# A change to a kernel

A Trainium2 kernel in raw Bass. Each change is traced through the code before it is run; then its result is given, and at the end why.

## The inputs

From the reference program:

~~~python
D_MODEL = 1024
BATCH = 1
SEQ = 256
DEPTH = 2
ATT_HEADS = 4
D_ATT = D_MODEL // 2
ATT_DV = D_ATT // ATT_HEADS
ATT_DK = ATT_DV // 2
CC_CH = D_MODEL // 4
CC_GROUPS = 4
CC_K = 31
SC_CH = D_MODEL // 4
SC_K = 3
D_MIX = D_ATT + CC_CH + SC_CH
Q_COLS = ATT_HEADS * 2 * ATT_DK
K_COLS = ATT_HEADS * 2 * ATT_DK
V_COLS = ATT_HEADS * ATT_DV
CC_COLS = 2 * CC_CH
SC_COLS = 3 * SC_CH
D_IN = Q_COLS + K_COLS + V_COLS + CC_COLS + SC_COLS
D_FF = ((8 * D_MODEL // 3 + 255) // 256) * 256
MEM_LEN = 256
XA_HEADS = 4
XA_HD = D_MODEL // XA_HEADS
Q_BLOCK = 128
EPS = 1e-6
kernel_name = "hymba_style_diffattn_conformer_shortconv_hybrid"
_drawn_inputs = setup_inputs
def setup_inputs(seed: int = 0) -> dict:
    key = jax.random.key(seed)
    ks = iter(jax.random.split(key, 40))
    def nrm(shape, scale):
        return jax.random.normal(next(ks), shape, jnp.float32) * scale
    def gain(shape):
        return 1.0 + nrm(shape, 0.02)
    L, D, F = DEPTH, D_MODEL, D_FF
    return {
        "x": nrm((BATCH, SEQ, D), 1.0),
        "mem": nrm((BATCH, MEM_LEN, D), 1.0),
        "ffn1_norm": gain((L, D)),
        "ffn1_w_gate": nrm((L, D, F), D ** -0.5),
        "ffn1_w_up": nrm((L, D, F), D ** -0.5),
        "ffn1_w_down": nrm((L, F, D), F ** -0.5),
        "mix_norm": gain((L, D)),
        "w_in": nrm((L, D, D_IN), D ** -0.5),
        "lam_q1": nrm((L, ATT_DK), 0.1),
        "lam_k1": nrm((L, ATT_DK), 0.1),
        "lam_q2": nrm((L, ATT_DK), 0.1),
        "lam_k2": nrm((L, ATT_DK), 0.1),
        "diff_subln": gain((L, ATT_DV)),
        "cc_dw": nrm((L, CC_K, CC_CH), CC_K ** -0.5),
        "cc_dw_b": nrm((L, CC_CH), 0.01),
        "cc_ln_g": gain((L, CC_CH)),
        "cc_ln_b": nrm((L, CC_CH), 0.01),
        "sc_dw": nrm((L, SC_K, SC_CH), SC_K ** -0.5),
        "w_out": nrm((L, D_MIX, D), D_MIX ** -0.5),
        "xa_norm": gain((L, D)),
        "mem_norm": gain((L, D)),
        "xa_wq": nrm((L, D, XA_HEADS * XA_HD), D ** -0.5),
        "xa_wkv": nrm((L, D, 2 * XA_HEADS * XA_HD), D ** -0.5),
        "xa_wo": nrm((L, XA_HEADS * XA_HD, D), D ** -0.5),
        "ffn2_norm": gain((L, D)),
        "ffn2_w_gate": nrm((L, D, F), D ** -0.5),
        "ffn2_w_up": nrm((L, D, F), D ** -0.5),
        "ffn2_w_down": nrm((L, F, D), F ** -0.5),
        "final_norm": gain((D,)),
    }
def setup_inputs(seed=0):
    import zlib
    import numpy as np
    out = dict(_drawn_inputs(seed))
    spreads = {}
    factors = {'ffn1_norm': 3.739,
     'lam_q1': 3.103,
     'lam_k2': 2.801,
     'diff_subln': 4.854,
     'cc_dw_b': 7.347,
     'cc_ln_g': 6.607,
     'cc_ln_b': 8.0,
     'xa_norm': 8.0,
     'mem_norm': 8.0,
     'ffn2_norm': 6.05,
     'final_norm': 2.745}
    for name, (base, spread) in spreads.items():
        noise = np.random.default_rng([zlib.crc32(name.encode()), seed]).standard_normal(out[name].shape)
        drawn = base * np.exp(spread * noise) if base else spread * noise
        out[name] = __import__('jax').numpy.asarray(drawn.astype(out[name].dtype))
    for name, factor in factors.items():
        out[name] = (out[name] * factor).astype(out[name].dtype)
    return out
~~~

## The kernel

This version passes the check below. Parts that the changes do not touch are left out, as marked.

~~~python
from contextlib import ExitStack
import concourse.bass as bass
from concourse import mybir
F32 = mybir.dt.float32
F32R = mybir.dt.float32r
BF16 = mybir.dt.bfloat16
ALU = mybir.AluOpType
ACT = mybir.ActivationFunctionType
AX_X = mybir.AxisListType.X
P = 128
EPS = 1e-6
NORMS = ("ffn1_norm", "mix_norm", "xa_norm", "ffn2_norm", "mem_norm")
D, T, L, F = 1024, 256, 2, 2816
HEADS, DK, DV = 4, 64, 128
CC, KC, KS = 256, 31, 3
XH, XD = 4, 256
KD = D // P
TT = T // P
N = 512
CF = N // 2
STEPS = F // CF
# ... lines 22 to 28 stand in the diff
B_IN = B_FFN1 + FFN_BLOCKS
B_KV = B_IN + 11
B_OUT = B_KV + 8
B_Q = B_OUT + 4
B_O = B_Q + 4
B_FFN2 = B_O + 4
# ... lines 35 to 58 left out
        self.sem, self.order, self.n, self.next = sem, {e: i for i, e in enumerate(events)}, len(events), 0
        assert len(self.order) == self.n
    def one(self, event):
        assert self.order[event] == self.next % self.n, event
        self.next += 1
        return 1
    def at(self, layer, event):
        return layer * self.n + self.order[event] + 1
def hymba_kernel(nc, x_d, mem_d, memT_d, w_d, par_d, const_d, fin_d, out_d):
    ctx = ExitStack()
    with ctx:
        def sb(name, shape, dt=F32):
            return ctx.enter_context(nc.sbuf_tensor(name, shape, dt))
        def sem(name):
            return ctx.enter_context(nc.semaphore(name))
        def signals(name, events):
            return Signals(sem(name), events)
# ... lines 76 to 85 left out
        const = sb("const", [P, NCONST])
        ident = const[:, K_ID:K_ID + P]
        mean_w = const[:, K_MEAN:K_MEAN + P]
# ... lines 89 to 97 stand in the diff
        nrinv = sb("nrinv", [P, TT])
        ssm = sb("ssm", [P, TT])
        rmem = sb("rmem", [P, TT])
        junk = sb("junk", [P, D], BF16)
        zqk = sb("zqk", [P, 2, TT, N])
        qkT = sb("qkT", [P, 2 * HEADS, T])
# ... lines 104 to 107 left out
        gbc = sb("gbc", [P, TT, N])
        gch = sb("gch", [P, TT, CC])
        sig = sb("sig", [P, TT, CC])
        u_pad = sb("u_pad", [P, 2, KC - 1 + T])
        s_pad = sb("s_pad", [P, 2, KS - 1 + T])
        gbT = sb("gbT", [P, 2, T])
        on_sb = sb("on_sb", [P, TT, HEADS, DV])
        acc = sb("acc", [P, 2, T])
# ... lines 116 to 122 stand in the diff
        probT = sb("probT", [P, 2, 2, P])
        o_sb = gch[:, :, :].rearrange("p t c -> p (t c)").rearrange("p (h d) -> p h d", h=HEADS)
        sg = sig
        h_sb = u_sb
        kx = sb("kx", [P, TT, D])
        m_raw = kx[:, :, :].rearrange("p t n -> p (t n)").rearrange("p (k m) -> p k m", k=KD)
        vx = sb("vx", [P, TT, D])
        kxT = sb("kxT", [P, KD, T])
        e_x = e_sb[:, :, 0, :]
        o_x = s_sb
        mx = sb("mx", [P, 2])
        nmx = sb("nmx", [P, 2, 2])
        den = sb("den", [P, 2, 2])
        rden = sb("rden", [P, 2])
        sso = sb("sso", [P, TT, HEADS])
        varo = sb("varo", [P, TT, HEADS])
        ro = sb("ro", [P, TT, HEADS])
        lam2 = sb("lam2", [P, 2])
        elam = sb("elam", [P, 2])
        lam = sb("lam", [P, 1])
        gsub = sb("gsub", [P, 1])
        fing = gbc[:, :, :].rearrange("p t n -> p (t n)")
        y = vx
        G = [ctx.enter_context(nc.psum_tensor(f"G{i}", [P, N], F32)) for i in range(4)]
        DB = [ctx.enter_context(nc.psum_tensor(f"D{i}", [P, N], F32)) for i in range(4)]
        s_x = [sem("x_loaded0"), sem("x_loaded1")]
# ... lines 149 to 160 left out
        s_rmem = sem("rmem_ready")
        s_ssm = sem("ssm_ready")
        s_xup = sem("x_updated")
# ... lines 164 to 173 left out
        s_hlo = sem("hT_lo_ready")
        s_gained = sem("x_times_final_gain")
# ... lines 176 to 192 stand in the diff
            + ["sso1", "on1", "oT0", "oT1"])
        att_pool = signals("att_pool", ["ro0", "ro1"])
        def steps(*parts):
            return [f"{name}{s + d}" for s in range(10) for name, d in parts if 0 <= s + d < 8]
        xa_pe = signals("xa_pe", ["hqT0", "S0"] + steps(("pT", 0), ("S", 1), ("pv", -1), ("oT", -2)) + ["hqT1"])
        xa_act = signals("xa_act", ["hq0", "hqT0", "exp0", "hq1"] + steps(("pT", 0), ("exp", 1), ("o", -1), ("oT", -2))
                         + ["hqT1"])
        xa_dve = signals("xa_dve", ["max0"] + steps(("rden", 0), ("max", 1), ("oT", -2)))
        for s_ in (xa_pe, xa_act):
            order = sorted(s_.order, key=s_.order.get)
# ... lines 203 to 209 stand in the diff
        SCALE = DK ** -0.5
        XSCALE = XD ** -0.5
        SLOPES = [2.0 ** (-8.0 * (h + 1) / HEADS) for h in range(HEADS)]
        def width(i):
            return (PIECES[i][1] - PIECES[i][0]) * N if i < len(PIECES) else BLOCK
# ... lines 215 to 230 left out
        def _(sp):
# ... lines 232 to 236 left out
            with sp.Fori(0, L) as l:
# ... lines 238 to 242 left out
                sp.dma_start(vx[:, :, :], mem_d.rearrange("(t p) n -> p t n", p=P)).then_inc(s_mem, 16)
# ... lines 244 to 248 left out
                sp.wait_ge(s_fin[t], 1)
                sp.dma_start(out_d[tok(t), :], y[:, t, :]).then_inc(s_out, 16)
# ... lines 251 to 275 stand in the diff
                last.then_inc(s_rinv, 1)
            product = kxT[:, 0:2, :]
            def taps(out, src, weights_at, n, ks, event):
                table = par[:, weights_at:weights_at + 2 * n].rearrange("p (c j) -> p c j", c=2)
                for j in ks:
                    w = table[:, :, j:j + 1].to_broadcast([P, 2, T])
                    last = nc.gpsimd.tensor_tensor(out if j == ks[0] else product, src[:, :, j:j + T], w, ALU.mult)
                    if j != ks[0]:
                        pool.drain()
                        last = nc.gpsimd.tensor_tensor(out, out, product, ALU.add)
                    if event is not None and j == ks[-1]:
                        last.then_inc(conv_pool.sem, conv_pool.one(event))
                    pool.drain()
            with pool.Fori(0, L) as l:
# ... lines 290 to 296 stand in the diff
                taps(acc_end, u_pad, C_CCW, KC, range(TAPS_V, KC), "acc")
                pool.wait_ge(conv_act.sem, conv_act.at(l, "gbT"))
                taps(accs[:, :, :], s_pad, C_SCW, KS, range(KS), None)
                nc.gpsimd.tensor_tensor(accs[:, :, :], accs[:, :, :], gbT[:, :, :], ALU.mult
# ... lines 301 to 307 stand in the diff
            norm(L, 0)
        @block.scalar
        def _(act):
            A = nc.scalar.activation
            def split(l, i, j=0):
                act.wait_ge(s_blk, l * NB + 2 * SLOTS * j + i + 1)
                s, W = i % SLOTS, width(i)
                act.wait_ge(w_in[s], 16 * (l * ROUNDS + 2 * j + i // SLOTS + 1))
                A(w_hi[:, s, 0:W], w_raw[:, s, 0:W], ACT.Copy).then_inc(s_hi, 1)
            def norm_start(l, phase, splits):
                for k in range(KD):
                    if k in splits:
                        split(l, splits[k])
                    act.wait_ge(s_xT, l * 32 + phase * 8 + k + 1)
                    if k >= 6:
                        act.wait_ge(s_alo, l * 32 + phase * 8 + k - 1)
                    A(a_hi[:, k, :], xT(k), ACT.Copy, scale=gain(NORMS[phase], k)).then_inc(s_ahi, 1)
# ... lines 325 to 333 stand in the diff
                act.wait_ge(s_blk, SLOTS + l * NB + (B_FFN1, B_FFN2)[f] + 6 * j + (3 * c + 1 if c else 2))
                for t in range(TT):
                    A(sg[:, t, :], G[2 * (c % 2) + t][:, 0:CF], ACT.Silu, scale=rinv[:, t:t + 1]
# ... lines 337 to 341 left out
            def memory_hi(l):
                act.wait_ge(s_mraw, 16 * l + 16)
                for k in range(KD):
                    last = A(m_hi[:, k, :], m_raw[:, k, :], ACT.Copy, scale=gain("mem_norm", k))
                last.then_inc(mm_.sem, mm_.one("hi"))
                for t in range(TT):
# ... lines 348 to 362 stand in the diff
                def step(j, c):
                    n = base + 3 * c
# ... lines 365 to 381 left out
            def mixer(l):
                norm_start(l, 1, {4: B_IN + 2})
                squares(l, 1, 0)
                squares(l, 1, 1)
                act.wait_ge(att_dve.sem, att_dve.at(l, "lam2"))
                A(elam[:, :], lam2[:, :], ACT.Exp).then_inc(att_act.sem, att_act.one("elam"))
# ... lines 388 to 395 stand in the diff
                  ).then_inc(conv_act.sem, conv_act.one("uT"))
                split(l, B_IN + 4)
                act.wait_ge(s_blk, SLOTS + l * NB + B_IN + 4)
                for t in range(TT):
                    last = A(gbc[:, t, :], G[2 + t][:, :], ACT.Copy, scale=rinv[:, t:t + 1])
                last.then_inc(conv_act.sem, conv_act.one("gbc"))
                split(l, B_IN + 5)
                split(l, B_IN + 6)
                act.wait_ge(conv_pe.sem, conv_pe.at(l, "sT"))
                A(s_pad[:, :, KS - 1:], DB[1][:, :].rearrange("p (c t) -> p c t", c=2), ACT.Copy
                  ).then_inc(conv_act.sem, conv_act.one("sT"))
                act.wait_ge(conv_pe.sem, conv_pe.at(l, "gbT"))
                A(gbT[:, :, :], DB[2][:, :].rearrange("p (c t) -> p c t", c=2), ACT.Copy
                  ).then_inc(conv_act.sem, conv_act.one("gbT"))
                split(l, B_IN + 7)
                for w, name in enumerate("qk"):
# ... lines 412 to 414 left out
                    last.then_inc(att_act.sem, att_act.one(name))
                    split(l, B_IN + 8 + 2 * w)
                    for b in range(2):
                        act.wait_ge(att_pe.sem, att_pe.at(l, f"{name}T{b}"))
                        last = A(qkT[:, 4 * w + 2 * b:4 * w + 2 * b + 2, :],
                                 DB[(3, 0, 1, 2)[2 * w + b]][:, :].rearrange("p (h t) -> p h t", h=2), ACT.Copy)
                    last.then_inc(att_act.sem, att_act.one(f"{name}T"))
# ... lines 422 to 426 left out
                last.then_inc(att_act.sem, att_act.one("v"))
                act.wait_ge(s_rmem, l + 1)
                def exp(u):
                    W = P * (u // HEADS + 1)
                    act.wait_ge(att_dve.sem, att_dve.at(l, f"max{u}"))
                    for c in range(2):
                        last = A(e_sb[:, u % 2, c, 0:W], s_sb[:, c, 0:W], ACT.Exp, scale=SCALE,
                                 bias=nmx[:, u % 2, c:c + 1], accum_out=den[:, u % 2, c:c + 1])
                    last.then_inc(att_act.sem, att_act.one(f"exp{u}"))
                def o_copy(t):
                    act.wait_ge(att_pe.sem, att_pe.at(l, f"pv{HEADS * t + HEADS - 1}"))
                    if t:
                        act.wait_ge(att_dve.sem, att_dve.at(l, "on0"))
                    A(o_sb[:, :, :], G[3][:, :].rearrange("p (h d) -> p h d", h=HEADS), ACT.Copy
                      ).then_inc(att_act.sem, att_act.one(f"o{t}"))
                exp(0)
                for u in units:
# ... lines 444 to 450 stand in the diff
                        act.wait_ge(conv_pool.sem, conv_pool.at(l, "sc"))
# ... lines 452 to 465 stand in the diff
                        for t in range(TT):
# ... lines 467 to 472 stand in the diff
                def kx_copy(ch):
                    act.wait_ge(att_pe.sem, att_pe.at(l, f"kx{ch}"))
                    for b in range(2):
                        last = A(kxT[:, 4 * ch + 2 * b:4 * ch + 2 * b + 2, :],
                                 G[b][:, :].rearrange("p (h t) -> p h t", h=2), ACT.Copy)
                    last.then_inc(att_act.sem, att_act.one(f"kx{ch}"))
                def o_hi(t):
                    act.wait_ge(att_pe.sem, att_pe.at(l, f"oT{t}"))
                    A(a_hi[:, A_ATT:, tok(t)], G[2 + t][:, :].rearrange("p (h t) -> p h t", h=HEADS), ACT.Copy,
                      scale=gsub[:, 0:1]).then_inc(att_act.sem, att_act.one(f"oT{t}"))
# ... lines 483 to 490 left out
            def cross(l):
# ... lines 492 to 495 left out
                def hq_copy(ch):
                    act.wait_ge(s_blk, SLOTS + l * NB + B_Q + 2 * ch + 2)
                    for t in range(TT):
                        last = A(hq[:, t, ch * N:(ch + 1) * N], G[2 * ch + t][:, :], ACT.Copy,
                                 scale=rinv[:, t:t + 1])
# ... lines 501 to 507 left out
                def exp(u):
                    act.wait_ge(xa_dve.sem, xa_dve.at(l, f"max{u}"))
                    A(e_x[:, u % 2, :], G[0][:, 0:T], ACT.Exp, scale=XSCALE, bias=nmx[:, u % 2, 0:1],
                      accum_out=den[:, u % 2, 0:1]).then_inc(xa_act.sem, xa_act.one(f"exp{u}"))
                def oT_hi(u):
                    h, t = u // 2, u % 2
                    act.wait_ge(xa_pe.sem, xa_pe.at(l, f"oT{u}"))
                    A(a_hi[:, 2 * h:2 * h + 2, tok(t)], G[3][:, 0:T].rearrange("p (k t) -> p k t", k=2),
                      ACT.Copy).then_inc(xa_act.sem, xa_act.one(f"oT{u}"))
                def probT_copy(u):
                    act.wait_ge(xa_pe.sem, xa_pe.at(l, f"pT{u}"))
                    A(probT[:, u % 2, :, :], G[1][:, 0:T].rearrange("p (k t) -> p k t", k=2), ACT.Copy
                      ).then_inc(xa_act.sem, xa_act.one(f"pT{u}"))
                def o_copy(u):
                    act.wait_ge(xa_dve.sem, xa_dve.at(l, f"rden{u}"))
                    act.wait_ge(xa_pe.sem, xa_pe.at(l, f"pv{u}"))
                    A(o_x[:, u % 2, :], G[2][:, 0:T], ACT.Copy, scale=rden[:, u % 2:u % 2 + 1]
                      ).then_inc(xa_act.sem, xa_act.one(f"o{u}"))
                split(l, B_Q + 3)
                hq_copy(0)
# ... lines 528 to 533 stand in the diff
                        hqT_copy(1)
                    if u < 8:
                        probT_copy(u)
                    if u < 7:
                        exp(u + 1)
# ... lines 539 to 542 left out
                    if u in XA_SPLITS:
                        split(l, XA_SPLITS[u])
            act.dma_start(const[:, 0:P], const_d[:, 0:P]).then_inc(s_id, 16)
            for n in range(2):
                act.dma_start(x[:, :, n * N:(n + 1) * N],
# ... lines 548 to 562 stand in the diff
            A(y[:, 0, :], y[:, 0, :], ACT.Copy, scale=rinv[:, 0:1]).then_inc(s_fin[0], 1)
        @block.vector
        def _(dve):
            V = nc.vector
            def split(l, i, j=0):
                dve.wait_ge(s_hi, l * NB + 2 * SLOTS * j + i + 1)
                s, W = i % SLOTS, width(i)
                V.tensor_tensor(w_lo[:, s, 0:W], w_raw[:, s, 0:W], w_hi[:, s, 0:W].bitcast(F32), ALU.subtract
                                ).then_inc(s_lo, 1)
            def a_lo_part(l, phase, ks):
                for k in ks:
                    dve.wait_ge(s_ahi, l * 32 + phase * 8 + k + 1)
                    V.scalar_tensor_tensor(a_lo[:, k, :], xT(k), gain(NORMS[phase], k),
                                           a_hi[:, k, :].bitcast(F32), ALU.mult, ALU.subtract).then_inc(s_alo, 1)
            def x_update(n, factor):
                for t in range(TT):
                    xs = x[:, t, n * N:(n + 1) * N]
                    V.scalar_tensor_tensor(xs, DB[2 * n + t][:, :], factor, xs, ALU.mult, ALU.add
                                           ).then_inc(s_xup, 1)
            def first_half(l, phase, factor):
                dve.wait_ge(s_half, l * 4 + phase + 1)
                x_update(0, factor)
# ... lines 585 to 590 left out
            def hidden(l, f, j, c):
                dve.wait_ge(s_rinv, l * 4 + 3 * f + 1)
                for t in range(TT):
                    dve.wait_ge(s_silu, l * 4 * STEPS + f * 2 * STEPS + 4 * j + 2 * c + t + 1)
                    V.scalar_tensor_tensor(h_sb[:, t, :], G[2 * (c % 2) + t][:, CF:2 * CF], rinv[:, t:t + 1],
                                           sg[:, t, :], ALU.mult, ALU.mult).then_inc(s_h, 1)
# ... lines 597 to 600 left out
            def ffn(l, f):
                base = (B_FFN1, B_FFN2)[f]
# ... lines 603 to 619 left out
                if f == 0:
                    dve.wait_ge(mm_.sem, mm_.at(l, "hi"))
                    for k in range(KD):
                        last = V.scalar_tensor_tensor(m_lo[:, k, :], m_raw[:, k, :], gain("mem_norm", k),
                                                      m_hi[:, k, :].bitcast(F32), ALU.mult, ALU.subtract)
                    last.then_inc(mm_.sem, mm_.one("lo"))
                step(PAIRS, 2)
# ... lines 627 to 636 stand in the diff
                    x_update(1, 0.5)
            def mixer(l):
                for i in range(2):
                    q, k = C_LAM + 2 * i * DK, C_LAM + (2 * i + 1) * DK
                    last = V.scalar_tensor_tensor(lamj[:, i, :], par[:, q:q + DK], 1.0, par[:, k:k + DK],
                                                  ALU.mult, ALU.mult, accum_out=lam2[:, i:i + 1])
                last.then_inc(att_dve.sem, att_dve.one("lam2"))
                V.tensor_scalar(gsub[:, :], col(C_SUB), col(C_REST), None, ALU.mult)
                dve.wait_ge(att_act.sem, att_act.at(l, "elam"))
# ... lines 646 to 656 stand in the diff
                last.then_inc(conv_dve.sem, conv_dve.one("u"))
                split(l, B_IN + 3)
                def taps(ks):
                    for j in ks:
                        for c in range(2):
                            w = col(C_CCW + c * KC + j)
                            src = u_pad[:, c, j:j + T]
                            if j == 0:
                                V.tensor_scalar(acc[:, c, :], src, w, col(C_CCB + c), ALU.mult, ALU.add)
                            else:
                                V.scalar_tensor_tensor(acc[:, c, :], src, w, acc[:, c, :], ALU.mult, ALU.add)
                        dve.drain()
                split(l, B_IN + 4)
                dve.wait_ge(conv_act.sem, conv_act.at(l, "uT"))
                taps(range(0, 3))
                split(l, B_IN + 5)
                taps(range(3, 6))
                dve.wait_ge(conv_act.sem, conv_act.at(l, "gbc"))
                dve.wait_ge(s_blk, SLOTS + l * NB + B_IN + 5)
                for t in range(TT):
                    last = V.scalar_tensor_tensor(gch[:, t, :], G[t][:, 0:CC], rinv[:, t:t + 1],
                                                  gbc[:, t, CC:2 * CC], ALU.mult, ALU.mult)
# ... lines 679 to 687 stand in the diff
                    dve.wait_ge(att_pe.sem, att_pe.at(l, f"S{u}"))
                    if u:
                        dve.wait_ge(att_act.sem, att_act.at(l, f"exp{u - 1}"))
                    dist = const[:, K_DIST + t * T:K_DIST + t * T + W]
                    for c in range(2):
                        V.scalar_tensor_tensor(s_sb[:, c, 0:W], dist, -SLOPES[h] / SCALE, DB[c][:, 0:W],
                                               ALU.mult, ALU.add)
                    dve.drain()
                    V.reduce_max(mx[:, :], s_sb[:, :, 0:W], AX_X)
                    dve.drain()
                    V.tensor_scalar(nmx[:, u % 2, :], mx[:, :], -SCALE, None, ALU.mult
                                    ).then_inc(att_dve.sem, att_dve.one(f"max{u}"))
                def combine(u):
                    W = P * (u // HEADS + 1)
                    dve.wait_ge(att_act.sem, att_act.at(l, f"exp{u}"))
                    V.reciprocal(rden[:, :], den[:, u % 2, :])
                    dve.drain()
                    V.tensor_scalar(rden[:, 1:2], rden[:, 1:2], lam[:, 0:1], None, ALU.mult)
                    dve.drain()
                    V.tensor_scalar(e_sb[:, u % 2, 1, 0:W], e_sb[:, u % 2, 1, 0:W], rden[:, 1:2], None, ALU.mult)
                    dve.drain()
                    if u:
                        dve.wait_ge(att_pe.sem, att_pe.at(l, f"aT{u - 1}"))
                    V.scalar_tensor_tensor(prob[:, 0:W], e_sb[:, u % 2, 0, 0:W], rden[:, 0:1],
                                           e_sb[:, u % 2, 1, 0:W], ALU.mult, ALU.subtract
                                           ).then_inc(att_dve.sem, att_dve.one(f"a{u}"))
                def o_squares(t):
                    dve.wait_ge(att_act.sem, att_act.at(l, f"o{t}"))
                    for h in range(HEADS):
                        last = V.scalar_tensor_tensor(on_sb[:, t, h, :], o_sb[:, h, :], 1.0, o_sb[:, h, :],
                                                      ALU.mult, ALU.mult, accum_out=sso[:, t, h:h + 1])
                    last.then_inc(att_dve.sem, att_dve.one(f"sso{t}"))
                def o_norm(t):
                    dve.wait_ge(att_pool.sem, att_pool.at(l, f"ro{t}"))
# ... lines 722 to 733 stand in the diff
                                        ).then_inc(conv_dve.sem, conv_dve.one("acc"))
                        dve.drain()
                    if u == 4:
                        dve.wait_ge(conv_pe.sem, conv_pe.at(l, "mean"))
                        for c in range(2):
                            V.tensor_tensor(acc[:, c, :], acc[:, c, :], DB[2][:, 0:T], ALU.subtract)
                        dve.drain()
                        V.tensor_tensor(sq[:, :, :], acc[:, :, :], acc[:, :, :], ALU.mult
                                        ).then_inc(conv_dve.sem, conv_dve.one("sq"))
# ... lines 743 to 745 left out
                    if u == 5:
                        o_norm(0)
                        dve.wait_ge(conv_act.sem, conv_act.at(l, "schi"))
                        V.tensor_tensor(a_lo[:, A_SC:A_SC + 2, :], accs[:, :, :],
                                        a_hi[:, A_SC:A_SC + 2, :].bitcast(F32), ALU.subtract
# ... lines 751 to 771 stand in the diff
                V.tensor_tensor(a_lo[:, A_CC:A_CC + 2, :], acc[:, :, :],
                                a_hi[:, A_CC:A_CC + 2, :].bitcast(F32), ALU.subtract
                                ).then_inc(conv_dve.sem, conv_dve.one("cclo"))
                def o_lo(t):
                    dve.wait_ge(att_act.sem, att_act.at(l, f"oT{t}"))
# ... lines 777 to 781 left out
                o_norm(1)
                o_lo(0)
# ... lines 784 to 791 stand in the diff
                split(l, B_O)
                def row_max(u):
                    dve.wait_ge(xa_pe.sem, xa_pe.at(l, f"S{u}"))
                    V.reduce_max(mx[:, u % 2:u % 2 + 1], G[0][:, 0:T], AX_X)
                    dve.drain()
                    V.tensor_scalar(nmx[:, u % 2, 0:1], mx[:, u % 2:u % 2 + 1], -XSCALE, None, ALU.mult
                                    ).then_inc(xa_dve.sem, xa_dve.one(f"max{u}"))
                def oT_lo(u):
                    h, t = u // 2, u % 2
                    dve.wait_ge(xa_act.sem, xa_act.at(l, f"oT{u}"))
                    V.tensor_tensor(a_lo[:, 2 * h:2 * h + 2, tok(t)],
                                    G[3][:, 0:T].rearrange("p (k t) -> p k t", k=2),
# ... lines 804 to 809 stand in the diff
                        V.reciprocal(rden[:, u % 2:u % 2 + 1], den[:, u % 2, 0:1]
                                     ).then_inc(xa_dve.sem, xa_dve.one(f"rden{u}"))
                    if u < 7:
# ... lines 813 to 821 stand in the diff
            dve.sem_inc(s_xup, FIRST)
            dve.wait_ge(s_init, 1)
            with dve.Fori(0, L) as l:
# ... lines 825 to 830 left out
            dve.drain()
            for t in range(TT):
                V.tensor_tensor(y[:, t, :], x[:, t, :], fing, ALU.mult).then_inc(s_gained, 1)
            dve.drain()
            dve.wait_ge(s_rinv, 4 * L + 1)
            V.tensor_scalar(y[:, 1, :], y[:, 1, :], rinv[:, 1:2], None, ALU.mult).then_inc(s_fin[1], 1)
        @block.tensor
        def _(pe):
# ... lines 839 to 872 left out
            def last_down(l, i, hi, lo, ks, phase):
                whi, wlo = weights(l, i)
                for c in range(2):
                    for n, k in enumerate(ks):
                        w = slice(n * D + c * N, n * D + (c + 1) * N)
                        for t in range(TT):
                            if (c, n, t) == (1, 1, 1):
                                pe.wait_ge(s_xup, FIRST + l * 16 + phase * 4 + 2)
# ... lines 881 to 894 left out
            def first_blocks(l, i, phase):
                def second_half():
                    pe.wait_ge(s_xup, FIRST + l * 16 + phase * 4)
# ... lines 898 to 914 left out
            def ffn(l, f):
                base = (B_FFN1, B_FFN2)[f]
# ... lines 917 to 945 left out
            def mixer(l):
# ... lines 947 to 952 left out
                pe.wait_ge(conv_act.sem, conv_act.at(l, "gbc"))
# ... lines 954 to 959 left out
                pe.wait_ge(att_act.sem, att_act.at(l, "q"))
# ... lines 961 to 963 left out
                pe.wait_ge(conv_act.sem, conv_act.at(l, "gbT"))
                pe.wait_ge(att_act.sem, att_act.at(l, "k"))
                transpose_pairs(lambda t, i: zqk[:, 1, t, i * P:(i + 1) * P], [DB[1], DB[2]], att_pe, ["kT0", "kT1"])
                wide(l, B_IN + 10, a_hi, a_lo, G[2:4], range(4, 8))
                def S(u):
# ... lines 969 to 975 left out
                    last.then_inc(att_pe.sem, att_pe.one(f"S{u}"))
                def aT(u):
# ... lines 978 to 980 left out
                    last.then_inc(att_pe.sem, att_pe.one(f"aT{u}"))
                def pv(u):
                    t, h = u // HEADS, u % HEADS
                    pe.wait_ge(att_act.sem, att_act.at(l, f"aT{u}"))
                    if u == HEADS:
                        pe.wait_ge(att_act.sem, att_act.at(l, "o0"))
# ... lines 987 to 989 left out
                    last.then_inc(att_pe.sem, att_pe.one(f"pv{u}"))
                pe.wait_ge(att_act.sem, att_act.at(l, "kT"))
                S(0)
                pe.wait_ge(mm_.sem, mm_.at(l, "lo"))
                def moment(event, src, bank):
                    if event == "mean":
                        pe.wait_ge(att_act.sem, att_act.at(l, "kv1"))
                    pe.wait_ge(conv_dve.sem, conv_dve.at(l, {"mean": "acc", "var": "sq"}[event]))
# ... lines 998 to 1001 left out
                for u in units:
                    if u in (4, 6):
                        pe.wait_ge(att_act.sem, att_act.at(l, f"kv{u // 2 - 2}"))
                    if u == 6:
                        pe.wait_ge(conv_act.sem, conv_act.at(l, "std"))
# ... lines 1007 to 1010 left out
                    if u == 0:
                        pe.wait_ge(att_act.sem, att_act.at(l, "v"))
# ... lines 1013 to 1020 left out
                def kx_transposes(ch):
                    transpose_pairs(lambda t, i: kx[:, t, (4 * ch + i) * P:(4 * ch + i + 1) * P], [G[0], G[1]],
                                    att_pe, [None, f"kx{ch}"])
                def o_transposes(t):
                    pe.wait_ge(att_dve.sem, att_dve.at(l, f"on{t}"))
# ... lines 1026 to 1035 stand in the diff
                o_transposes(1)
                pe.wait_ge(att_act.sem, att_act.at(l, "kx0"))
                kx_transposes(1)
                pe.wait_ge(att_dve.sem, att_dve.at(l, "oT1"))
# ... lines 1040 to 1042 left out
            def cross(l):
                pe.wait_ge(att_act.sem, att_act.at(l, "kx1"))
# ... lines 1045 to 1060 left out
                def pT(u):
                    pe.wait_ge(xa_act.sem, xa_act.at(l, f"exp{u}"))
# ... lines 1063 to 1102 left out
            pe.wait_ge(s_x[0], 16)
            x_transposes(range(4))
            pe.wait_ge(s_x[1], 16)
# ... lines 1106 to 1120 left out
    at = 0
# ... lines 1122 to 1197 left out
~~~

## The check

Each version is built for the chip and then run in the instruction-level simulator with its race detector on. The run must end, and the outputs must be finite and agree with the reference within bounds. A version can fail by a data race, a semaphore race, a deadlock, NaN or inf, wrong values, a read of memory that it has not written, or a refusal by the build. The simulator fills memory that was never written with NaN and refuses most reads of bytes that still belong to an earlier tile.

## Change 1, to the kernel above

~~~diff
--- before.py
+++ after.py
@@ -22,7 +22,7 @@
 PAIRS = (STEPS - 3) // 2
 BLOCK = 2048
 SLOTS = 3
-FIRST = 3
+FIRST = 4
 FFN_BLOCKS = 3 * STEPS
 PIECES = ((0, 1), (1, 2), (2, 4))
 B_FFN1 = len(PIECES) - 1
@@ -89,9 +89,9 @@
         par = sb("par", [P, NPAR])
         zeros = sb("zeros", [P, N], BF16)
         half = sb("half", [P, 8])
-        over_d = sb("over_d", [P, 8])
         over_dv = sb("over_dv", [P, 8])
-        eps = sb("eps", [P, 1])
+        eps = sb("eps", [P, 8])
+        one = sb("one", [P, 1])
         ssq = sb("ssq", [P, 2, TT])
         var = sb("var", [P, TT])
         rinv = sb("rinv", [P, TT])
@@ -116,7 +116,7 @@
         accs = sb("accs", [P, 2, T])
         acc_end = on_sb[:, 1, :, :].rearrange("p h d -> p (h d)").rearrange("p (c t) -> p c t", c=2)
         sq = sig
-        rstd = sb("rstd", [P, T])
+        std = sb("std", [P, T])
         s_sb = sb("s_sb", [P, 2, T])
         e_sb = sb("e_sb", [P, 2, 2, T])
         prob = sb("prob", [P, T])
@@ -176,17 +176,17 @@
         s_fin = [sem("final_ready0"), sem("final_ready1")]
         mm_ = signals("mem_ready", ["hi", "lo"])
         conv_pe = signals("conv_pe", ["uT", "sT", "gbT", "mean", "var"])
-        conv_act = signals("conv_act", ["ecg", "uT", "gbc", "sT", "gbT", "std", "schi", "esilu", "cchi"])
+        conv_act = signals("conv_act", ["sig", "uT", "gbc", "sT", "gbT", "std", "schi", "sigmoid", "cchi"])
         conv_dve = signals("conv_dve", ["u", "gch", "acc", "sq", "sclo", "norm", "cc", "cclo"])
         conv_pool = signals("conv_pool", ["acc", "sc"])
         units = range(TT * HEADS)
         att_pe = signals("att_pe", ["qT0", "qT1", "kT0", "kT1", "S0", "S1"] + [
             f"{e}{u + d}" for u in units for e, d in (("pv", -1), ("aT", 0), ("S", 2))
-            if 0 <= u + d < len(units) and f"{e}{u + d}" != "pv7"] + ["pv7", "kx0", "oT0", "oT1", "kx1"])
+            if 0 <= u + d < len(units) and f"{e}{u + d}" != "pv7"] + ["kx0", "pv7", "oT0", "oT1", "kx1"])
         att_act = signals("att_act", ["elam", "q", "qT", "k", "kT", "v", "exp0"] + [
             e for u in units for e in
-            ([f"exp{u + 1}"] if u + 1 < len(units) else []) + [f"aT{u}"] + (["o0"] if u == 4 else [])
-            + ([f"kv{u // 2}"] if u % 2 else [])] + ["o1", "kx0", "oT0", "oT1", "kx1"])
+            ([f"exp{u + 1}"] if u + 1 < len(units) else []) + ([f"kv{u // 2}"] if u % 2 else [])
+            + [f"aT{u}"] + (["o0"] if u == 4 else [])] + ["o1", "kx0", "oT0", "oT1", "kx1"])
         att_dve = signals("att_dve", ["lam2", "lam", "max0"] + [
             e for u in units for e in
             [f"a{u}"] + ([f"max{u + 1}"] if u + 1 < len(units) else []) + (["sso0"] if u == 4 else []) + (["on0"] if u == 5 else [])]
@@ -203,7 +203,7 @@
             order.remove("hqT1")
             order.insert(order.index("pT1"), "hqT1")
             s_.order = {e: i for i, e in enumerate(order)}
-        XA_SPLITS = {1: B_O + 1, 3: B_O + 2, 5: B_O + 3, 7: B_FFN2, 9: B_FFN2 + 1}
+        XA_SPLITS = {4: B_O + 2, 6: B_O + 3, 8: B_FFN2, 9: B_FFN2 + 1}
         XA_BLOCKS = {4: 0, 6: 1, 8: 2}
         TAPS_V = 18
         TAPS_V = 18
@@ -251,25 +251,23 @@
             sp.wait_ge(s_out, 16 * TT)
         @block.gpsimd
         def _(pool):
-            def rsqrt(out, sum_sq, v, scale, n):
-                nc.gpsimd.tensor_tensor(v, sum_sq, scale[:, 0:n], ALU.mult)
-                pool.drain()
-                nc.gpsimd.tensor_scalar(v, v, EPS, None, ALU.add)
+            def rsqrt(out, mean_sq, v, n):
+                nc.gpsimd.tensor_tensor(v, mean_sq, eps[:, 0:n], ALU.add)
                 pool.drain()
                 return nc.gpsimd.tensor_tensor(out, v, half[:, 0:n], ALU.pow)
             nc.gpsimd.memset(half[:, :], -0.5)
-            nc.gpsimd.memset(over_d[:, :], 1.0 / D)
             nc.gpsimd.memset(over_dv[:, :], 1.0 / DV)
             nc.gpsimd.memset(zeros[:, :], 0.0)
             nc.gpsimd.memset(u_pad[:, :, :], 0.0)
             nc.gpsimd.memset(s_pad[:, :, :], 0.0)
+            nc.gpsimd.memset(one[:, :], 1.0)
             nc.gpsimd.memset(eps[:, :], EPS).then_inc(s_init, 1)
             pool.drain()
             def norm(l, phase):
                 pool.wait_ge(s_ssq, l * 4 + phase + 1)
                 nc.gpsimd.tensor_tensor(var[:, :], ssq[:, 0, :], ssq[:, 1, :], ALU.add)
                 pool.drain()
-                last = rsqrt(rinv[:, :], var[:, :], var[:, :], over_d, TT)
+                last = rsqrt(rinv[:, :], var[:, :], var[:, :], TT)
                 if phase == 1:
                     pool.drain()
                     last = nc.gpsimd.tensor_scalar(nrinv[:, :], rinv[:, :], -1.0, None, ALU.mult)
@@ -290,7 +288,7 @@
                 norm(l, 0)
                 pool.drain()
                 pool.wait_ge(s_ssm, l + 1)
-                rsqrt(rmem[:, :], ssm[:, :], var[:, :], over_d, TT).then_inc(s_rmem, 1)
+                rsqrt(rmem[:, :], ssm[:, :], var[:, :], TT).then_inc(s_rmem, 1)
                 pool.drain()
                 norm(l, 1)
                 pool.wait_ge(conv_act.sem, conv_act.at(l, "uT"))
@@ -301,7 +299,9 @@
                                         ).then_inc(conv_pool.sem, conv_pool.one("sc"))
                 for t in range(TT):
                     pool.wait_ge(att_dve.sem, att_dve.at(l, f"sso{t}"))
-                    rsqrt(ro[:, t, :], sso[:, t, :], varo[:, t, :], over_dv, HEADS
+                    nc.gpsimd.tensor_tensor(varo[:, t, :], sso[:, t, :], over_dv[:, 0:HEADS], ALU.mult)
+                    pool.drain()
+                    rsqrt(ro[:, t, :], varo[:, t, :], varo[:, t, :], HEADS
                           ).then_inc(att_pool.sem, att_pool.one(f"ro{t}"))
                 norm(l, 2)
                 norm(l, 3)
@@ -325,9 +325,9 @@
             def squares(l, phase, n):
                 for t in range(TT):
                     act.drain()
-                    if t == 0:
-                        act.wait_ge(s_xup, FIRST + l * 16 + phase * 4 - 2 * (1 - n))
-                    last = A(junk[:, 0:N], x[:, t, n * N:(n + 1) * N], ACT.Square, accum_out=ssq[:, n, t:t + 1])
+                    act.wait_ge(s_xup, FIRST + l * 16 + phase * 4 - 3 + 2 * n + t)
+                    last = A(junk[:, 0:N], x[:, t, n * N:(n + 1) * N], ACT.Square, scale=D ** -0.5,
+                             accum_out=ssq[:, n, t:t + 1])
                 if n == 1:
                     last.then_inc(s_ssq, 1)
             def silu(l, f, j, c):
@@ -348,15 +348,12 @@
                     act.drain()
                     if t == 0:
                         act.wait_ge(s_mem, 16 * l + 16)
-                    last = A(junk[:, :], vx[:, t, :], ACT.Square, accum_out=ssm[:, t:t + 1])
+                    last = A(junk[:, :], vx[:, t, :], ACT.Square, scale=D ** -0.5, accum_out=ssm[:, t:t + 1])
                 last.then_inc(s_ssm, 1)
             def ffn(l, f):
                 base = (B_FFN1, B_FFN2)[f]
-                if f == 0:
-                    norm_start(l, 0, {0: 0, 1: 1, 2: 2, 4: 3, 6: 4})
-                else:
-                    norm_start(l, 3, {4: base + 2})
-                    squares(l, 3, 0)
+                norm_start(l, 3 * f, {4: base + 2} if f else {0: 0, 1: 1, 2: 2, 4: 3, 6: 4})
+                squares(l, 3 * f, 0)
                 squares(l, 3 * f, 1)
                 act.wait_ge(s_rinv, l * 4 + 3 * f + 1)
                 silu(l, f, 0, 0)
@@ -388,8 +385,11 @@
                 act.wait_ge(s_rinv, l * 4 + 2)
                 act.wait_ge(s_blk, SLOTS + l * NB + B_IN + 2)
                 for t in range(TT):
-                    last = A(sig[:, t, :], G[t][:, CC:2 * CC], ACT.Exp, scale=nrinv[:, t:t + 1])
-                last.then_inc(conv_act.sem, conv_act.one("ecg"))
+                    A(sig[:, t, :], G[t][:, CC:2 * CC], ACT.Exp, scale=nrinv[:, t:t + 1])
+                act.drain()
+                A(sig[:, :, :], sig[:, :, :], ACT.Ln, bias=one[:, 0:1])
+                act.drain()
+                A(sig[:, :, :], sig[:, :, :], ACT.Exp, scale=-1.0).then_inc(conv_act.sem, conv_act.one("sig"))
                 split(l, B_IN + 3)
                 act.wait_ge(conv_pe.sem, conv_pe.at(l, "uT"))
                 A(u_pad[:, :, KC - 1:], DB[0][:, :].rearrange("p (c t) -> p c t", c=2), ACT.Copy
@@ -444,7 +444,7 @@
                     split(l, B_KV + u + 2)
                     if u == 5:
                         act.wait_ge(conv_pe.sem, conv_pe.at(l, "var"))
-                        A(rstd[:, :], DB[3][:, 0:T], ACT.Sqrt, bias=eps[:, 0:1]).then_inc(conv_act.sem, conv_act.one("std"))
+                        A(std[:, :], DB[3][:, 0:T], ACT.Sqrt, bias=eps[:, 0:1]).then_inc(conv_act.sem, conv_act.one("std"))
                     if u + 1 < len(units):
                         exp(u + 1)
                     if u == 5:
@@ -452,14 +452,11 @@
                         A(a_hi[:, A_SC:A_SC + 2, :], accs[:, :, :], ACT.Copy).then_inc(conv_act.sem, conv_act.one("schi"))
                     if u == 7:
                         act.wait_ge(conv_dve.sem, conv_dve.at(l, "norm"))
-                        A(sq[:, :, :], acc[:, :, :], ACT.Exp, scale=-1.0
-                          ).then_inc(conv_act.sem, conv_act.one("esilu"))
-                    act.wait_ge(att_pe.sem, att_pe.at(l, f"aT{u}"))
-                    kt = u // HEADS + 1
-                    A(probT[:, 0, 0:kt, :], G[2][:, 0:kt * P].rearrange("p (k t) -> p k t", k=kt), ACT.Copy
-                      ).then_inc(att_act.sem, att_act.one(f"aT{u}"))
-                    if u == 4:
-                        o_copy(0)
+                        A(sq[:, :, :], acc[:, :, :], ACT.Exp, scale=-1.0)
+                        act.drain()
+                        A(sq[:, :, :], sq[:, :, :], ACT.Ln, bias=one[:, 0:1])
+                        act.drain()
+                        A(sq[:, :, :], sq[:, :, :], ACT.Exp, scale=-1.0).then_inc(conv_act.sem, conv_act.one("sigmoid"))
                     if u % 2:
                         act.wait_ge(s_blk, SLOTS + l * NB + B_KV + u + 1)
                         ch = u // 2
@@ -467,6 +464,12 @@
                             last = A((kx, vx)[ch // 2][:, t, (ch % 2) * N:(ch % 2 + 1) * N], kv_banks(ch)[t][:, :],
                                      ACT.Copy, scale=rmem[:, t:t + 1])
                         last.then_inc(att_act.sem, att_act.one(f"kv{ch}"))
+                    act.wait_ge(att_pe.sem, att_pe.at(l, f"aT{u}"))
+                    kt = u // HEADS + 1
+                    A(probT[:, 0, 0:kt, :], G[2][:, 0:kt * P].rearrange("p (k t) -> p k t", k=kt), ACT.Copy
+                      ).then_inc(att_act.sem, att_act.one(f"aT{u}"))
+                    if u == 4:
+                        o_copy(0)
                 act.wait_ge(conv_dve.sem, conv_dve.at(l, "cc"))
                 A(a_hi[:, A_CC:A_CC + 2, :], acc[:, :, :], ACT.Copy).then_inc(conv_act.sem, conv_act.one("cchi"))
                 o_copy(1)
@@ -528,6 +531,7 @@
                 split(l, B_O)
                 hqT_copy(0)
                 exp(0)
+                split(l, B_O + 1)
                 hq_copy(1)
                 for u in range(10):
                     if u == 1:
@@ -548,15 +552,13 @@
                               x_d[:, n * N:(n + 1) * N].rearrange("(t p) n -> p t n", p=P)).then_inc(s_x[n], 16)
             act.dma_start(const[:, P:], const_d[:, P:]).then_inc(s_const, 16)
             act.wait_ge(s_init, 1)
-            act.wait_ge(s_x[0], 16)
-            squares(0, 0, 0)
             with act.Fori(0, L) as l:
                 act.wait_ge(s_par, 16 * l + 16)
                 ffn(l, 0)
                 mixer(l)
                 cross(l)
                 ffn(l, 1)
-                squares(l + 1, 0, 0)
+            squares(L, 0, 0)
             squares(L, 0, 1)
             act.wait_ge(s_gained, 1)
             act.wait_ge(s_rinv, 4 * L + 1)
@@ -627,10 +629,9 @@
                 if f == 0:
                     split(l, base + FFN_BLOCKS)
                 hidden_lo(l, f, PAIRS, 2, slot=1)
+                first_half(l, 3 * f, 0.5)
                 if f == 0:
                     split(l, base + FFN_BLOCKS + 1)
-                first_half(l, 3 * f, 0.5)
-                if f == 0:
                     second_half(l, 0, B_IN - 1, 0.5, B_IN + 2)
                 else:
                     dve.wait_ge(s_blk, SLOTS + l * NB + NB)
@@ -646,11 +647,7 @@
                 V.scalar_tensor_tensor(lam[:, :], elam[:, 0:1], col(C_INIT), elam[:, 1:2], ALU.add, ALU.subtract
                                        ).then_inc(att_dve.sem, att_dve.one("lam"))
                 dve.wait_ge(s_rinv, l * 4 + 2)
-                dve.wait_ge(conv_act.sem, conv_act.at(l, "ecg"))
-                V.tensor_scalar(sig[:, :, :], sig[:, :, :], 1.0, None, ALU.add)
-                dve.drain()
-                V.reciprocal(sig[:, :, :], sig[:, :, :])
-                dve.drain()
+                dve.wait_ge(conv_act.sem, conv_act.at(l, "sig"))
                 for t in range(TT):
                     last = V.scalar_tensor_tensor(u_sb[:, t, :], G[t][:, 0:CC], rinv[:, t:t + 1], sig[:, t, :],
                                                   ALU.mult, ALU.mult)
@@ -679,9 +676,10 @@
                 last.then_inc(conv_dve.sem, conv_dve.one("gch"))
                 split(l, B_IN + 6)
                 taps(range(6, 8))
-                for n in range(5):
+                for n in range(4):
                     split(l, B_IN + 7 + n)
                     taps(range(8 + 2 * n, 10 + 2 * n))
+                split(l, B_KV)
                 def scores(u):
                     t, h = u // HEADS, u % HEADS
                     W = P * (t + 1)
@@ -722,12 +720,14 @@
                     for h in range(HEADS):
                         last = V.tensor_scalar(on_sb[:, t, h, :], o_sb[:, h, :], ro[:, t, h:h + 1], None, ALU.mult)
                     last.then_inc(att_dve.sem, att_dve.one(f"on{t}"))
+                scores(0)
                 split(l, B_KV + 1)
-                scores(0)
                 for u in units:
                     combine(u)
                     if u + 1 < len(units):
                         scores(u + 1)
+                    if u < TAPS_V - 16:
+                        taps([16 + u])
                     if u == 3:
                         dve.wait_ge(conv_pool.sem, conv_pool.at(l, "acc"))
                         V.tensor_tensor(acc[:, :, :], acc[:, :, :], acc_end, ALU.add
@@ -751,21 +751,17 @@
                                         ).then_inc(conv_dve.sem, conv_dve.one("sclo"))
                     if u == 6:
                         dve.wait_ge(conv_act.sem, conv_act.at(l, "std"))
-                        V.reciprocal(rstd[:, :], rstd[:, :])
+                        V.reciprocal(std[:, :], std[:, :])
                         dve.drain()
                         for c in range(2):
-                            V.tensor_tensor(acc[:, c, :], acc[:, c, :], rstd[:, :], ALU.mult)
+                            V.tensor_tensor(acc[:, c, :], acc[:, c, :], std[:, :], ALU.mult)
                         dve.drain()
                         for c in range(2):
                             last = V.tensor_scalar(acc[:, c, :], acc[:, c, :], col(C_LNG + c), col(C_LNB + c),
                                                    ALU.mult, ALU.add)
                         last.then_inc(conv_dve.sem, conv_dve.one("norm"))
                     if u == 7:
-                        dve.wait_ge(conv_act.sem, conv_act.at(l, "esilu"))
-                        V.tensor_scalar(sq[:, :, :], sq[:, :, :], 1.0, None, ALU.add)
-                        dve.drain()
-                        V.reciprocal(sq[:, :, :], sq[:, :, :])
-                        dve.drain()
+                        dve.wait_ge(conv_act.sem, conv_act.at(l, "sigmoid"))
                         V.tensor_tensor(acc[:, :, :], acc[:, :, :], sq[:, :, :], ALU.mult
                                         ).then_inc(conv_dve.sem, conv_dve.one("cc"))
                 dve.wait_ge(conv_act.sem, conv_act.at(l, "cchi"))
@@ -784,8 +780,8 @@
                 split(l, B_OUT + 3)
                 o_lo(1)
                 split(l, B_Q)
+                first_half(l, 1, 1.0)
                 split(l, B_Q + 1)
-                first_half(l, 1, 1.0)
                 second_half(l, 1, B_OUT + 3, 1.0, B_Q + 2)
             def cross(l):
                 split(l, B_Q + 3)
@@ -804,6 +800,7 @@
                                     a_hi[:, 2 * h:2 * h + 2, tok(t)].bitcast(F32), ALU.subtract
                                     ).then_inc(xa_dve.sem, xa_dve.one(f"oT{u}"))
                 row_max(0)
+                split(l, B_O + 1)
                 for u in range(10):
                     if u < 8:
                         dve.wait_ge(xa_act.sem, xa_act.at(l, f"exp{u}"))
@@ -813,9 +810,10 @@
                         row_max(u + 1)
                     if u >= 2:
                         oT_lo(u - 2)
-                    if u in XA_SPLITS:
+                    if u < 9 and u in XA_SPLITS:
                         split(l, XA_SPLITS[u])
                 first_half(l, 2, 1.0)
+                split(l, XA_SPLITS[9])
                 second_half(l, 2, B_O + 3, 1.0, B_FFN2 + 2)
             lamj = v_sb[:, 0, 0:2 * DK].rearrange("p (a k) -> p a k", a=2)
             dve.sem_inc(s_lo, SLOTS)
@@ -1026,10 +1024,11 @@
                     for h in range(HEADS):
                         last = TR(G[2 + t][:, h * P:(h + 1) * P], on_sb[:, t, h, :], ident)
                     last.then_inc(att_pe.sem, att_pe.one(f"oT{t}"))
+                pe.wait_ge(att_act.sem, att_act.at(l, "kv2"))
+                kx_transposes(0)
                 pe.wait_ge(conv_dve.sem, conv_dve.at(l, "sclo"))
                 pe.wait_ge(att_act.sem, att_act.at(l, "kv3"))
                 out(0, between=lambda: pv(7))
-                kx_transposes(0)
                 o_transposes(0)
                 pe.wait_ge(conv_dve.sem, conv_dve.at(l, "cclo"))
                 out(1)
~~~

### Trace

1. Hunks in order.
- `FIRST` goes 3 to 4 (base of `s_xup`).
- `over_d` is dropped, `eps` widens to [P,8], `one` [P,1] is added.
- `rstd` becomes `std`; `ecg`/`esilu` become `sig`/`sigmoid`.
- `att_pe` puts `kx0` before `pv7`; `att_act` puts `kv` before `aT`.
- `XA_SPLITS` loses `B_O + 1` and moves the rest.
- Pool `rsqrt` is now add-eps then pow; 1/DV is multiplied outside it.
- `squares` waits per `t` and scales by `D ** -0.5`; the memory squares scale too.
- The `squares(l, 0, 0)` calls move into `ffn`.
- Both sigmoids become Exp, Ln, Exp on ACT, in place.
- ACT's kv copy moves ahead of the aT copy.
- ACT and DVE split `B_O + 1` early.
- DVE: `first_half` moves earlier in three places, taps 16 and 17 enter the unit loop, `scores(0)` precedes `split(B_KV + 1)`.
- PE: `kx_transposes(0)` moves before `out(0)`, with a `kv2` wait.

2. `s_xup` values. `dve.sem_inc(s_xup, FIRST)` gives 4, then `x_update` adds one per `t`: 4 per phase, 16 per layer. The wait is `FIRST + l * 16 + phase * 4 - 3 + 2 * n + t`. At l=0, phase 0 the waits are 1, 2, 3, 4, all met by the start increment. At l=0, phase 1 they are 5, 6, 7, 8: exactly the four updates in the order n=0 t=0, n=0 t=1, n=1 t=0, n=1 t=1. At L=2 after the loop they are 33 to 36, and 4+32 = 36 is the final total. The PE waits also use `FIRST`, so they shift alike. Only DVE is shown incrementing.

3. Removed `act.wait_ge(s_x[0], 16)`. Can `squares(0, 0, 0)` read x before the DMA lands, since the start increment says nothing about loading? It now runs after `norm_start`, whose last trip waits `s_xT` ≥ 8. The PE waits `s_x[0]` before `x_transposes(range(4))` and `s_x[1]` before what follows, so the eighth transpose implies both loads. Closed by `act.wait_ge(s_xT, l * 32 + phase * 8 + k + 1)`.

4. Is `ssq[:, 0]` overwritten before the pool reads it? Each ffn waits `s_rinv` after its squares, so phase 3 is consumed before `squares(l+1, 0, 0)`, and likewise before `squares(L, 0, 0)`. `junk` is rewritten only after `act.drain()`.

5. Norm arithmetic. (x/32)² summed over both halves gives the mean square; adding eps and raising to -0.5 matches the old formula. `ssm` likewise. `sso` is unscaled, and `varo = sso * over_dv` followed by a drain supplies the scaling. Slices `eps[:, 0:2]` and `eps[:, 0:4]` match their operands, all in SBUF, legal for GpSimd. The eps memset is followed by `pool.drain()`.

6. `one` is read by ACT as a bias. Its memset comes before the eps memset that carries `s_init`. In the Trainium skill's GPSIMD reference each core takes its own 16 partitions of each instruction in turn, and completion needs all eight cores, so the later memset's completion covers the earlier one. ACT waits `s_init` before its loop. `std` still uses `eps[:, 0:1]`. SBUF bytes: minus 32, plus 28, plus 4; no growth.

7. Sigmoid chains: exp(-ln(1+exp(-z))) is the sigmoid. Overflow? The gate input is near unit variance. The layer-norm output carries a gain near 6.6, so |z| is around 30; exp(30) ≈ 1e13, its log is 30, all finite. Drains stand between the in-place steps, the last one increments `sig` or `sigmoid`, and DVE waits for that. For `sq`, the PE's read for `var` precedes `std`, then `norm`, which ACT awaits before writing.

8. `att_act` order against code: at odd u the code runs `exp(u+1)`, kv copy, aT copy; at u=4 it runs `exp5`, `aT4`, `o0`. The list agrees. Can the kv wait before `aT{u}` deadlock? It needs `s_blk` ≥ SLOTS + l·NB + B_KV + u + 1, i.e. block B_KV+u. For u=1 that block needs DVE's `split(B_KV + 1)`, which follows `scores(0)`; that needs `S0`, issued before the unit loop. For u=7 the PE needs `aT5`, already copied, and the ACT waits before it (`norm`) come from DVE at u=6, which does not need `aT7`. The line issuing the kv blocks is left out; the `kv{u // 2 - 2}` waits at u=4 and 6 fit one block per u. No printed wait makes block B_KV+u depend on `aT{u}`.

9. Taps. The old n range 0..4 gave taps 8..17. Now 8..15 come first, then `taps([16])` at u=0 and `taps([17])` at u=1. `TAPS_V - 16` = 2, so the count is complete before `acc` is summed at u=3, and each tap ends in a drain. `split(B_KV)` still follows `B_IN + 10`, so `s_lo` stays ascending.

10. `kx_transposes(0)` early writes G[0], G[1]. It needs kx, hence kv0 and kv1, both before kv2 in `att_act`. Are the banks free? `kv_banks` is left out. Mean (DB[2]) waits kv1 and u=6 waits `std` (DB[3]), which points to odd chunks in DB[2:4]; scores use DB[0:2], aT uses G[2], o uses G[3]. That leaves G[0:2] for kv0 and kv2, and `wait_ge(... "kv2")` orders their read. `pv7` follows inside `out(0)`, so `kx0`, `pv7`, `oT0`, `oT1`, `kx1` matches the new list. ACT copies `kx0` after `o1`, and nothing in `out(0)` is shown waiting on that copy.

11. Cross splits. ACT's order is B_Q+3, B_O, B_O+1, then +2 at u=4, +3 at 6, B_FFN2 at 8, +1 at 9: ascending. Each needs the block three earlier: B_O+1 needs B_Q+2; B_O+2 needs B_Q+3; B_O+3 needs B_O (PE u=4); B_FFN2 needs B_O+1 (u=6); B_FFN2+1 needs B_O+2 (u=8). PE block 1 at u=6 needs the early split; block 2 at u=8 needs the split at u=4. Does the early split close a cycle? ACT has issued `exp0` and DVE `max0` before it; `pv0` needs `probT_copy(0)`, which already sat behind `hq_copy(1)` and block B_Q+3. None found.

12. DVE `first_half` earlier. Its `s_half` comes from the block before (B_IN-1, B_OUT+3, B_O+3), which needs neither B_IN+1, B_Q+1 nor B_FFN2+1. Those splits then follow in ascending order, before `second_half`. No cycle appears.

13. No fault has been found. The riskiest access is the early write of G[0] and G[1], closed by the `kv2` wait, with the bank map inferred. Next is the early x read, closed by the `s_xT` wait. The forecast is a pass.

Verdict before the run: it passes the check (chance of passing: 88 in 100).

### Result

The version failed with a data race.

~~~text
RaceCondition: Single-core race (core 0)
WRITE(rden) without proper synchronization with prior op READ(rden) which is Activation instruction #227, but this WRITE is only synchronized with Activation instructions through #226.
Prior Instruction I-1129 : ACT Activation wait:S[xa_pe]>=R[Activation_tmp_1126] out=[dt.float32@s_sb_set:[[512, 128], [1, 256]]] in=[dt.float32@G2_set:[[512, 128], [1, 256]], 0, dt.float32@rden_set:[[2, 128], [1, 1]], 0] func=ActivationFunctionType.Copy  update:S[xa_act]++1
Current Instruction I-2201 : DVE Reciprocal wait:S[xa_act]>=R[DVE_tmp_2198] out=[dt.float32@rden_set:[[2, 128], [1, 1]]] in=[dt.float32@den_set:[[4, 128], [1, 1]]]  update:S[xa_dve]++1
~~~

## Trying a fix

The message's WRITE(rden) is DVE's `V.reciprocal` in `cross`; the READ(rden), ACT #227, is `o_copy`. Both use column `u % 2`, so `rden2` must follow `o0`. DVE waits only `exp2`. In `xa_act`, step 1 is `pT1`, `exp2`, `o0`, which fits #226 as `exp2` and #227 as `o0`. The old `XA_SPLITS[1]` made DVE wait `s_hi` after ACT's `o0`; moving `B_O + 1` ahead of the loop removed that order. From `u = 3` on, `oT_lo(u - 3)` waits an `oT` that follows `o{u - 2}`, so only `rden2` is bare. A repair can supply an ACT-to-DVE wait on `o{u - 2}`. Placing it at the reciprocal covers every reuse whatever the splits do, and keeps the early split.

~~~diff
--- before.py
+++ after.py
@@ -805,4 +805,6 @@
                     if u < 8:
                         dve.wait_ge(xa_act.sem, xa_act.at(l, f"exp{u}"))
+                        if u >= 2:
+                            dve.wait_ge(xa_act.sem, xa_act.at(l, f"o{u - 2}"))
                         V.reciprocal(rden[:, u % 2:u % 2 + 1], den[:, u % 2, 0:1]
                                      ).then_inc(xa_dve.sem, xa_dve.one(f"rden{u}"))
~~~

The new wait counts the increment of the very activation that reads `rden`. `o{u - 2}` needs `rden{u - 2}` and `pv{u - 2}`, both one step back, so no cycle with `rden{u}` appears. No signal is added and all increments of `xa_act` come from ACT in order. What remains is a fault that the first stop hid, in the later ffn phase or the second layer, where left-out lines matter; a pass is likely. Chance of passing: 88 in 100.

The patched version passed the check.

The pass confirms that the wait on `o{u - 2}` closes the reported race, and nothing else stopped the check; the patched version was not run on a chip. It cures the fault and keeps the early split. At `u = 2` DVE gives up its overlap with `o0`; for `u` 3 to 7 the order already held. In the forecast "both one step back" is false: `rden{u - 2}` is two trips back, `pv{u - 2}` one.

## Why change 1 failed

A buffer column that another engine reads may be rewritten only behind a wait that orders the write after the last read of that column, and the signal that fills the other operand, here `exp{u}`, is not that signal. The rule comes from the Trainium skill's architecture page: engines synchronise only through semaphores. Before the change only the split at u=1 supplied the order. A chip could scale head 0 by the wrong reciprocal (not run), since `pv0` comes after `S2` and leaves DVE room to go first.

The trace in hindsight. Step 11 went wrong. It followed the moved splits only as block and slot traffic and looked for a cycle. It assumed that a split carries no other ordering, though step 1 had noted that "`XA_SPLITS` loses `B_O + 1`".

Listing the two-column buffers in the loop, each with its last reader and the wait before its reuse, would have shown it. `row_max(2)` waits only for `S2`, and `xa_pe` places `pv0` after `S2`, so that closes nothing. Step 13 then ranked risks without this access. Step 1 also overstated the hunk when it said that `XA_SPLITS` "moves the rest": the entry `9: B_FFN2 + 1` keeps its key. Step 10 asked too much when it said that `kx_transposes(0)` needs kv0 and kv1: it reads columns 0 to 511 of `kx`, which kv0 alone fills. That slip is harmless, since the `kv2` wait covers both.

The recounted numbers of steps 2, 6 and 9 stand: `s_xup` waits 1 to 4 and 33 to 36, SBUF growth of zero, and taps 8 to 17.

To carry over. When a change moves or drops a paired step such as a split from a pipelined loop, list what its wait also ordered, and recheck every buffer that one engine reads and another rewrites, for a wait that places the last read before the reuse.
